# A change to a kernel

A Trainium2 kernel in raw Bass. Each change is traced through the code before it is run; then its result is given, and at the end why.

## The inputs

From the reference program:

~~~python
D_MODEL = 1024
BATCH = 1
SEQ = 256
DEPTH = 1
DEC_BATCH = 8
DEC_SEQ = 16
PAST_LEN = 512
CHUNK = 64
EPS = 1e-6
DN_HEADS = 4
DN_HEAD_DIM = 128
DN_WIDTH = DN_HEADS * DN_HEAD_DIM
DN_CONV = 4
SC_WIDTH = 256
SC_CONV = 3
MEM_LEN = 256
MEM_HEADS = 4
MEM_HEAD_DIM = 64
MEM_WIDTH = MEM_HEADS * MEM_HEAD_DIM
MIX_WIDTH = DN_WIDTH + SC_WIDTH + MEM_WIDTH
N_BRANCH = 3
IN_WIDTH = 4 * DN_WIDTH + 2 * DN_HEADS + 3 * SC_WIDTH + MEM_WIDTH + N_BRANCH * D_MODEL
N_EXPERTS = 32
TOP_K = 4
D_FF = D_MODEL
SWIGLU_ALPHA = 1.702
SWIGLU_LIMIT = 7.0
kernel_name = 'hybrid_deltanet_shortconv_mem_moe_stream_step'
~~~

The reference program's inputs, by name, type and shape:

~~~text
x_prompt: float32 [1, 256, 1024]
x_sample: float32 [8, 16, 1024]
mem_prompt: float32 [1, 256, 1024]
state_dn: float32 [1, 8, 4, 128, 128]
state_dn_conv: float32 [1, 8, 3, 1536]
state_sc_conv: float32 [1, 8, 2, 256]
cache_mem_k: float32 [1, 8, 256, 4, 64]
cache_mem_v: float32 [1, 8, 256, 4, 64]
w_in: float32 [1, 1024, 6152]
dn_conv_w: float32 [1, 4, 1536]
dn_A_log: float32 [1, 4]
dn_dt_bias: float32 [1, 4]
dn_norm_w: float32 [1, 128]
sc_conv_w: float32 [1, 3, 256]
mem_norm_w: float32 [1, 1024]
w_mem_kv: float32 [1, 1024, 512]
w_br: float32 [1, 1024, 1024]
w_o: float32 [1, 1024, 1024]
norm1_w: float32 [1, 1024]
norm2_w: float32 [1, 1024]
w_router: float32 [1, 1024, 32]
b_router: float32 [1, 32]
w_gate: float32 [1, 32, 1024, 1024]
b_gate: float32 [1, 32, 1024]
w_up: float32 [1, 32, 1024, 1024]
b_up: float32 [1, 32, 1024]
w_down: float32 [1, 32, 1024, 1024]
b_down: float32 [1, 32, 1024]
final_norm_w: float32 [1024]
~~~

## The kernel

This version passes the check below. Parts that the changes do not touch are left out, as marked.

~~~python
from contextlib import ExitStack
import concourse.bass as bass
import numpy as np
# ... lines 4 to 9 stand in the diff
ACT = mybir.ActivationFunctionType
AX = mybir.AxisListType
EPS = 1e-6
HEADS = 4
CAP = 64
LIMIT = 7.0
ALPHA = 1.702
LEVELS = (1, 2, 4, 8, 16, 32)
CONST_COLS = {}
# ... lines 19 to 25 stand in the diff
CONST_WIDTH = _at
def constant_table():
    i = np.arange(P)[:, None]
    j = np.arange(P)[None, :]
    table = np.zeros((P, CONST_WIDTH), np.float32)
    def put(name, value):
        a, n = CONST_COLS[name]
        table[:, a:a + n] = value
    put("ident", i == j)
    put("ones", 1.0)
    for name, block in (("prompt", 64), ("sample", 16)):
        put(f"upto_{name}", (i // block == j // block) & (i <= j))
        put(f"block_{name}", i // block == j // block)
    put("before", i < j)
# ... lines 40 to 48 stand in the diff
    KT8 = D // P
    E = A["w_router"].shape[2]
    TILES = 3
    TOK = TILES * P
    NSEQ = A["x_sample"].shape[0]
    LS = A["x_sample"].shape[1]
    MAX_OVER = TOK * 4 // CAP
    NQKV = 12
    LP = 3 + 256
    WP = LP + NSEQ * (3 + LS)
    SP2 = 2 + 256
    WS = SP2 + NSEQ * (2 + LS)
    TRUNK_PIECES = 17
    LAST_TRUNK = [max(n for n in range(TRUNK_PIECES) if n % 4 == s) for s in range(4)]
    ctx = ExitStack()
    with ctx:
        def sb(name, shape, dt=F32):
# ... lines 66 to 93 stand in the diff
        def const(name):
            a, n = CONST_COLS[name]
            return cst[:, a:a + n]
        ident = const("ident")
        ones = const("ones")
        def piece(slot):
# ... lines 100 to 134 left out
        sig = wk[:, 0:1536].rearrange("p (a n) -> p a n", a=4)
        x2 = xn[:, :].rearrange("p (a n) -> p a n", a=3)
        x2T = r1[:, 0:3072].rearrange("p (t n) -> p t n", t=KT8)
        w2b = r1[:, 3072:4096]
        split = rq[:, :].bitcast(BF16).rearrange("p (k a n) -> p k a n", k=3, a=3)
        wr = qm[:, 0:256].rearrange("p (t e) -> p t e", t=KT8)
# ... lines 141 to 162 stand in the diff
            ktr kT qm sc soft pexp pn ptr pT pv ym
# ... lines 164 to 170 stand in the diff
        vlink, plink, mlink, olink = sem("vlink"), sem("plink"), sem("mlink"), sem("olink")
        block = ctx.enter_context(nc.Block())
        win = A["w_in"][0].rearrange("(p t) n -> p t n", t=KT8)
        wbr = A["w_br"][0].rearrange("(k p) n -> p k n", p=P)
        wo = A["w_o"][0].rearrange("(k p) n -> p k n", p=P)
# ... lines 176 to 178 left out
        for half in range(2):
# ... lines 180 to 183 left out
        wg = A["w_gate"][0].rearrange("e (p t) n -> e p t n", t=KT8)
        wu = A["w_up"][0].rearrange("e (p t) n -> e p t n", t=KT8)
        wd = A["w_down"][0].rearrange("e (f p) n -> e p f n", p=P)
# ... lines 187 to 191 left out
        def _(sp_):
            dma = sp_.dma_start
            def through(n):
                if n < 7:
                    sp_.wait_ge(S["pj"], 2 + 4 * n + (1 if n >= 4 else 0))
                elif n < 15:
                    sp_.wait_ge(S["gz"], 12 if n < 11 else 24)
                else:
                    sp_.wait_ge(S["wo"], 3 * (n - 14))
            def trunk_piece(n):
                if n >= 4:
                    through(n - 4)
                dma(piece(n % 4), trunk[n]).then_inc(loaded[n % 4], 16)
            dma(h[:, 0:2, :], A["x_prompt"][0].rearrange("(a p) d -> p a d", p=P)).then_inc(S["x_in"], 16)
            dma(h[:, 2, :], x_s).then_inc(S["x_in"], 16)
            dma(cst[:, :], A["consts"]).then_inc(S["cst"], 16)
            dma(mem, A["mem_prompt"][0].rearrange("(a p) d -> p a d", p=P)).then_inc(S["mem_in"], 16)
            trunk_piece(0)
            dma(cwr[0:24, :], A["state_dn_conv"][0].rearrange("s r c -> (s r) c")).then_inc(S["rows_in"], 16)
            dma(cwr[24:28, :], A["dn_conv_w"][0]).then_inc(S["rows_in"], 16)
            dma(scr[0:16, :], A["state_sc_conv"][0].rearrange("s r c -> (s r) c")).then_inc(S["rows_in"], 16)
            dma(scr[16:19, :], A["sc_conv_w"][0]).then_inc(S["rows_in"], 16)
            for k, name in enumerate(("norm1_w", "norm2_w", "mem_norm_w")):
                dma(norms[:, k * KT8:(k + 1) * KT8], A[name][0].rearrange("(p t) -> p t", t=KT8)).then_inc(S["vec_in"], 16)
            dma(norms[:, 24:25], A["dn_norm_w"][0].rearrange("(p o) -> p o", o=1)).then_inc(S["vec_in"], 16)
            dma(hb[:, 0:4], A["dn_A_log"].partition_broadcast(P).rearrange("p o h -> p (o h)")).then_inc(S["vec_in"], 16)
            dma(hb[:, 4:8], A["dn_dt_bias"].partition_broadcast(P).rearrange("p o h -> p (o h)")).then_inc(S["vec_in"], 16)
# ... lines 219 to 221 left out
            dma(wab[:, :, :], win[:, :, 1536:1544]).then_inc(S["wab_in"], 16)
            trunk_piece(4)
            sp_.wait_ge(S["pjev"], 2)
            for k in range(2):
                dma(outs[5 + k][0, 0].rearrange("(a p) h d -> p a (h d)", p=P),
                    kvp[:, :, 256 * k:256 * k + 256]).then_inc(S["kv_out"], 16)
            dma(kc, A["cache_mem_k"][0].rearrange("s (m p) h d -> p s m (h d)", p=P)).then_inc(S["kc_in"], 16)
            dma(vc, A["cache_mem_v"][0].rearrange("s (m p) h d -> p s m (h d)", p=P)).then_inc(S["vc_in"], 16)
            for n in range(5, 10):
                trunk_piece(n)
            sp_.wait_ge(S["cor"], 4)
            dma(outs[3][0, 0], cor[0:3, :]).then_inc(S["corout"], 16)
            dma(outs[8][0].rearrange("s r c -> (s r) c"), cor[3:27, :]).then_inc(S["corout"], 16)
            dma(outs[4][0, 0], scor[0:2, :]).then_inc(S["out"], 16)
            dma(outs[9][0].rearrange("s r c -> (s r) c"), scor[2:18, :]).then_inc(S["out"], 16)
            sp_.wait_ge(S["ktr"], 9)
            dma(states, A["state_dn"][0].rearrange("s h k v -> k s h v")).then_inc(S["st_in"], 16)
            sp_.wait_ge(S["st_all"], 1)
            dma(outs[2][0, 0].rearrange("h k v -> k h v"), st[:, :, :]).then_inc(S["out"], 16)
            sp_.wait_ge(S["st_all"], 2)
            dma(outs[7][0].rearrange("s h k v -> k s h v"), states).then_inc(S["out"], 16)
            for n in range(10, TRUNK_PIECES):
                trunk_piece(n)
            sp_.wait_ge(S["ym"], 3)
            dma(wr, A["w_router"][0].rearrange("(p t) e -> p t e", t=KT8)).then_inc(S["rout_in"], 16)
            dma(br, A["b_router"].partition_broadcast(P).rearrange("p o e -> p (o e)")).then_inc(S["rout_in"], 16)
            sp_.wait_ge(S["mrg"], 24)
            dma(w2b, A["norm2_w"].partition_broadcast(P).rearrange("p o d -> p (o d)")).then_inc(S["rout_in"], 16)
# ... lines 250 to 279 stand in the diff
            sp_.wait_ge(S["fout"], 48)
            sp_.wait_ge(S["out"], 64)
            sp_.wait_ge(S["kv_out"], 32)
            sp_.wait_ge(S["corout"], 32)
        upto = [const("upto_prompt"), const("upto_prompt"), const("upto_sample")]
        blockones = [const("block_prompt"), const("block_prompt"), const("block_sample")]
# ... lines 286 to 288 left out
        def _(pe):
            mm = nc.tensor.matmul
            def tr(out, in_, n=P):
                return nc.tensor.transpose(out, in_, ident[0:n, 0:n])
            pe.wait_ge(S["cst"], 16)
            for t in range(5):
# ... lines 295 to 297 left out
                src = xs[:, t, :] if t < 3 else xs_mem[:, t - 3, :]
# ... lines 299 to 313 left out
            pe.wait_ge(loaded[0], 16)
# ... lines 315 to 357 left out
            for s in range(9):
                if s >= 8:
                    pe.wait_ge(S["kT"], s - 7)
                for b in range(2):
                    for m in range(2):
                        src = kc[:, s, m, b * P:(b + 1) * P] if s < 8 else kvp[:, m, b * P:(b + 1) * P]
# ... lines 364 to 404 left out
            for t in range(TILES):
                cols = slice(t * P, (t + 1) * P)
# ... lines 407 to 467 left out
                else:
                    pe.wait_ge(S["st_in"], 16)
                    for hh in range(HEADS):
                        o = bank(5)[:, hh * P:(hh + 1) * P]
                        for s in range(NSEQ):
                            c = slice(s * LS, (s + 1) * LS)
                            mm(o[:, c], states[:, s, hh, :], nwk[:, hh, c], start=(s == 0), stop=False,
                               skip_group_check=True)
# ... lines 476 to 482 left out
                    for hh in range(HEADS):
                        o = bank(0)[:, hh * P:(hh + 1) * P]
                        for s in range(NSEQ):
                            c = slice(s * LS, (s + 1) * LS)
                            mm(o[:, c], states[:, s, hh, :], qd[:, hh, c], start=(s == 0), stop=False,
                               skip_group_check=True)
# ... lines 489 to 565 left out
            pe.wait_ge(S["accrd"], 1)
            def gather(n):
                pe.wait_ge(S["P"], n + 1)
# ... lines 569 to 638 stand in the diff
            own = [0]
            def link(ins):
                own[0] += 1
                ins.then_inc(S["tabs"], 1)
# ... lines 643 to 655 left out
            f(cw[:, :], bank(2)[:, 0:374], ACT.Copy).then_inc(S["cwT"], 1)
# ... lines 657 to 722 left out
            for t in range(TILES):
# ... lines 724 to 730 left out
                for n in range(1, len(tile_levels[t])):
                    k = LEVEL_STEPS[t] + n
                    act.wait_ge(S["Yready"], k)
                    f(Ym, bank(7).rearrange("p (h n) -> p h n", h=4), ACT.Copy).then_inc(S["uready"], 1)
                act.wait_ge(S["wkt"], t + 1)
                f(nwk, bank(4).rearrange("p (h n) -> p h n", h=4), ACT.Copy, scale=-1.0).then_inc(S["nwk"], 1)
                if t < 2:
                    for b in range(2):
                        act.wait_ge(S["u"], 2 * t + b + 1)
                        f(um[64 * b:64 * b + 64, :, :], bank(5)[64 * b:64 * b + 64, :].rearrange("p (h n) -> p h n", h=4),
                          ACT.Copy).then_inc(S["uev"], 1)
                    act.wait_ge(S["snew"], 2 * t + 2)
                else:
                    act.wait_ge(S["u"], 5)
                    f(uT, bank(5).rearrange("p (h n) -> p h n", h=4), ACT.Copy).then_inc(S["utr"], 1)
                    act.wait_ge(S["u"], 6)
                    f(um, bank(2).rearrange("p (h n) -> p h n", h=4), ACT.Copy).then_inc(S["uev"], 1)
# ... lines 748 to 753 left out
            for k in range(24):
# ... lines 755 to 757 left out
                f(sig[:, k % 4, :], bank(2 * (k % 4))[:, 0:TOK], ACT.Sigmoid).then_inc(S["gsig"], 1)
# ... lines 759 to 765 left out
            for k, dst in enumerate((bg, bu)):
                last = f(dst[:, 0:256], bank(6)[:, 256 * k:256 * k + 256], ACT.Copy)
            last.then_inc(S["bT"], 1)
            act.wait_ge(S["lgx"], 1)
            f(rt[2], rt[1], ACT.Exp).then_inc(S["lgx"], 1)
            act.wait_ge(S["gtr"], 1)
# ... lines 772 to 801 stand in the diff
            last.then_inc(S["fss"], 1)
            act.wait_ge(S["frt"], 1)
            f(small[:, 46:49], small[:, 40:43], ACT.Sqrt).then_inc(S["frt"], 1)
        @block.vector
        def _(dve):
            v = nc.vector
            own = [0]
            def link(ins):
                own[0] += 1
                ins.then_inc(vlink, 1)
# ... lines 812 to 815 left out
            v.tensor_scalar(small[:, 40:45], small[:, 40:45], 1.0 / D, EPS, ALU.mult, ALU.add).then_inc(S["ss"], 1)
            dve.wait_ge(S["rt5"], 1)
            link(v.reciprocal(small[:, 52:57], small[:, 46:51]))
            for t in range(5):
                src, dst = (h[:, t, :], xs[:, t, :]) if t < 3 else (mem[:, t - 3, :], xs_mem[:, t - 3, :])
                v.tensor_scalar(dst, src, small[:, 52 + t:53 + t], None, ALU.mult).then_inc(S["xs"], 1)
# ... lines 822 to 855 left out
            for c in range(NQKV):
# ... lines 857 to 860 left out
                for j in range(1, 4):
                    ins = v.scalar_tensor_tensor(out=conv_acc[:, 0:n], in0=xp[:, c, j:j + n], scalar=cwv[:, c, 24 + j:25 + j],
# ... lines 863 to 902 left out
            v.tensor_copy(gv[:, :, 4:8], small[:, 144:156].rearrange("p (a k) -> p a k", a=3)).then_inc(S["gates"], 1)
# ... lines 904 to 920 left out
            for t in range(TILES):
                cols = slice(t * P, (t + 1) * P)
# ... lines 923 to 994 left out
                v.tensor_scalar(osq, bv4(1), 1.0 / P, EPS, ALU.mult, ALU.add).then_inc(S["onorm"], 1)
# ... lines 996 to 998 left out
                v.tensor_tensor(dg[:, :, cols], dg[:, :, cols], oS, ALU.mult).then_inc(S["yd"], 1)
            for k in range(24):
                half, c, b = k // 12, k // 3 % 4, k % 3
# ... lines 1002 to 1005 left out
                if b == 0:
                    ins = v.tensor_tensor(dst, sig[:, k % 4, :], z, ALU.mult)
                else:
                    link(v.tensor_tensor(sig[:, k % 4, :], sig[:, k % 4, :], z, ALU.mult))
                    dve.wait_ge(S["mrg"], k)
                    ins = v.tensor_tensor(dst, dst, sig[:, k % 4, :], ALU.add)
                ins.then_inc(S["mrg"], 1)
            for k in range(2):
                for a in range(TILES):
                    n = 3 * k + a
                    dve.wait_ge(S["wo"], n + 1)
                    v.tensor_tensor(h[:, a, 512 * k:512 * k + 512], h[:, a, 512 * k:512 * k + 512], bank(n),
                                    ALU.add).then_inc(S["hadd"], 1)
            dve.wait_ge(S["ss2"], 1)
            v.tensor_scalar(small[:, 40:43], small[:, 40:43], 1.0 / D, EPS, ALU.mult, ALU.add).then_inc(S["rt2"], 1)
# ... lines 1021 to 1026 left out
            for a in range(TILES):
                dve.wait_ge(S["x2tr"], a + 1)
                v.tensor_copy(x2T[:, :, a * P:(a + 1) * P], bank(2 * a, 2).rearrange("p (t n) -> p t n", t=KT8))\
                    .then_inc(S["x2T"], 1)
            dve.wait_ge(S["wo"], 6)
            link(v.tensor_copy(split[:, 0, :, :], x2))
            link(v.tensor_tensor(x2, x2, split[:, 0, :, :], ALU.subtract))
# ... lines 1034 to 1039 stand in the diff
            top = small[:, 216:240].rearrange("p (a k) -> p a k", a=3)
            for a in range(TILES):
                last = v.max(top[:, a, :], lg[:, a, :])
            link(last)
            be = lambda x: x.to_broadcast([P, 3, E])
# ... lines 1045 to 1053 left out
            link(v.tensor_tensor(t4_, t4_, be(small[:, 244:247].unsqueeze(2)), ALU.is_le))
            link(v.tensor_tensor(t4_, t4_, t3, ALU.mult))
            link(v.tensor_tensor(mask, mask, t4_, ALU.add))
            v.tensor_tensor(t1, lg, be(top[:, :, 0:1]), ALU.subtract).then_inc(S["lgx"], 1)
            dve.wait_ge(S["lgx"], 2)
# ... lines 1059 to 1066 stand in the diff
            link(v.tensor_tensor(t1, t1, mask, ALU.mult))
            link(v.tensor_scalar(pos[:, :, 0:E], t1, -1.0, None, ALU.add))
            cnt = t2[:, 0, :]
            nb = t2[:, 1, :]
# ... lines 1071 to 1079 left out
            link(v.tensor_tensor(big, const("rounds").unsqueeze(2).to_broadcast([P, MAX_OVER, E]),
                                 end.unsqueeze(1).to_broadcast([P, MAX_OVER, E]), ALU.is_ge))
# ... lines 1082 to 1084 left out
            link(v.tensor_tensor(lst[:, 1, :], const("rounds"), lst[:, 1, :], ALU.subtract))
            v.tensor_scalar(shift[:, :], lst[:, 1, :], 1.0, float(CAP), ALU.add, ALU.mult)
            v.tensor_scalar(over[0:1, 1:1 + MAX_OVER], lst[0:1, 0, :], float(E - 1), None, ALU.min)
            v.tensor_copy(over[0:1, 0:1], end[0:1, E - 1:E]).then_inc(S["overx"], 1)
            dve.wait_ge(S["bdm"], 1)
            dve.wait_ge(S["bT"], 1)
# ... lines 1091 to 1150 stand in the diff
            dve.wait_ge(S["frt"], 2)
            dve.wait_ge(S["fw_in"], 16)
            link(v.reciprocal(small[:, 52:55], small[:, 46:49]))
# ... lines 1154 to 1160 stand in the diff
        'norm1_w', 'norm2_w', 'w_router', 'b_router', 'w_gate', 'b_gate', 'w_up', 'b_up', 'w_down', 'b_down',
        'final_norm_w']
_OUTS = [(1, 256, 1024), (8, 16, 1024), (1, 1, 4, 128, 128), (1, 1, 3, 1536), (1, 1, 2, 256), (1, 1, 256, 4, 64),
         (1, 1, 256, 4, 64), (1, 8, 4, 128, 128), (1, 8, 3, 1536), (1, 8, 2, 256)]
# ... lines 1165 to 1175 left out
    for i, shape in enumerate(_OUTS):
# ... lines 1177 to 1180 left out
~~~

## The check

Each version is built for the chip and then run in the instruction-level simulator with its race detector on. The run must end, and the outputs must be finite and agree with the reference within bounds. A version can fail by a data race, a semaphore race, a deadlock, NaN or inf, wrong values, a read of memory that it has not written, or a refusal by the build. The simulator fills memory that was never written with NaN and refuses most reads of bytes that still belong to an earlier tile.

## Change 1, to the kernel above

~~~diff
--- before.py
+++ after.py
@@ -4,6 +4,7 @@
 from concourse import mybir
 P = 128
 F32 = mybir.dt.float32
+F32R = mybir.dt.float32r
 BF16 = mybir.dt.bfloat16
 I32 = mybir.dt.int32
 ALU = mybir.AluOpType
@@ -19,7 +20,7 @@
 _at = 0
 for _name, _n in (
     ("ident", P), ("ones", P), ("upto_prompt", P), ("upto_sample", P), ("block_prompt", P), ("block_sample", P),
-    ("before", P), *((f"level{s}", P) for s in LEVELS), ("seq", 8), ("slots", CAP), ("rounds", 24), ("offsets", 5),
+    ("before", P), *((f"level{s}", P) for s in LEVELS), ("seq", 8), ("slots2", 2 * CAP), ("fold", CAP), ("rounds", 24),
 ):
     CONST_COLS[_name] = (_at, _n)
     _at += _n
@@ -40,9 +41,9 @@
     for s in LEVELS:
         put(f"level{s}", (i // (2 * s) == j // (2 * s)) & (i // s % 2 == 1) & (j // s % 2 == 0))
     put("seq", i // 16 == np.arange(8)[None, :])
-    put("slots", np.arange(CAP)[None, :])
+    put("slots2", np.arange(2 * CAP)[None, :] % CAP)
     put("rounds", np.arange(24)[None, :])
-    put("offsets", CAP * np.arange(1, 6)[None, :])
+    put("fold", i % CAP == np.arange(CAP)[None, :])
     return table
 def build(nc, A):
     D = A["x_prompt"].shape[2]
@@ -66,28 +67,64 @@
             return ctx.enter_context(nc.sbuf_tensor("sb_" + name, shape, dt))
         def sem(name):
             return ctx.enter_context(nc.semaphore("s_" + name))
-        ring = sb("ring", [P, 6, 4096])
-        h = sb("h", [P, TILES, D])
-        xn = sb("xn", [P, 3072])
-        r1 = sb("r1", [P, NQKV * WP])
-        rq = sb("rq", [P, 4608])
-        dg = sb("dg", [P, HEADS, TOK])
-        sbb = sb("sbb", [P, 2, TOK])
-        sp = sb("sp", [P, 2, WS])
-        mq = sb("mq", [P, 2, TOK])
-        qm = sb("qm", [P, 2048])
-        kvp = sb("kvp", [P, 2, 512])
-        wk = sb("wk", [P, 2048])
-        cw = sb("cw", [P, 12 * 28 + 2 * 19])
-        co = sb("co", [P, 12 * 27 + 2 * 18])
-        scor = sb("scor", [18, 256])
-        cst = sb("cst", [P, CONST_WIDTH])
-        st = sb("st", [P, HEADS, P])
-        wab = sb("wab", [P, KT8, 8])
-        norms = sb("norms", [P, 3 * KT8 + 1])
-        hb = sb("hb", [P, 8])
-        small = sb("small", [P, 256])
-        over = sb("over", [1, 1 + MAX_OVER], I32)
+        slab_words = 53056
+        slab_at = (nc.sbuf_base + 31) // 32 * 32
+        sb("slab", [P, slab_words])
+        at = {}
+        cursor = [0]
+        def lay(name, shape, dt=F32, over=None, skip=0):
+            words = int(np.prod(shape[1:]))
+            words = (words + 7) // 8 * 8
+            if over is None:
+                at[name] = cursor[0]
+                cursor[0] += words
+                assert cursor[0] <= slab_words, (name, cursor[0])
+            else:
+                at[name] = at[over] + skip
+            return nc.alloc_sbuf_tensor_at("sb_" + name, shape, dt, offset=slab_at + 4 * at[name])
+        ring = lay("ring", [P, 6, 4096])
+        h = lay("h", [P, TILES, D])
+        r1 = lay("r1", [P, NQKV * WP])
+        xn = lay("xn", [P, 3072])
+        rq = lay("rq", [P, 4608])
+        dg = lay("dg", [P, HEADS, TOK])
+        sbb = lay("sbb", [P, 2, TOK])
+        sp = lay("sp", [P, 2, WS])
+        qm = lay("qm", [P, 2048])
+        kvp = lay("kvp", [P, 2, 512])
+        wk = lay("wk", [P, 2048])
+        mq = lay("mq", [P, 2, TOK])
+        st = lay("st", [P, HEADS, P])
+        cw = lay("cw", [P, 12 * 28 + 2 * 19])
+        co = lay("co", [P, 12 * 27 + 2 * 18])
+        scor = lay("scor", [18, 256])
+        cst = lay("cst", [P, CONST_WIDTH])
+        wab = lay("wab", [P, KT8, 8])
+        norms = lay("norms", [P, 3 * KT8 + 1])
+        hb = lay("hb", [P, 8])
+        small = lay("small", [P, 256])
+        over = lay("over", [1, 1 + MAX_OVER], I32)
+        pos = lay("pos", [P, 3, E], over="scor")
+        gate = lay("gate", [P, 3, E], over="scor", skip=96)
+        shift = lay("shift", [P, MAX_OVER], over="scor", skip=192)
+        w_hi = [lay(f"w_hi{k}", [P, 2048], F32R, over="dg", skip=2048 * k) for k in range(2)]
+        w_lo = [lay(f"w_lo{k}", [P, 2048], F32R, over="dg", skip=4096 + 2048 * k) for k in range(2)]
+        assert at["dg"] + 8192 <= at["mq"]
+        xparts = lay("xparts", [P, KT8, P], F32R, over="r1")
+        hparts = lay("hparts", [P, 8, P], F32R, over="r1", skip=1024)
+        g_sb = lay("g_sb", [P, 1024], over="r1", skip=2048)
+        u_sb = lay("u_sb", [P, 1024], over="r1", skip=3072)
+        y_sb = lay("y_sb", [P, 1024], over="r1", skip=4096)
+        hg = lay("hg", [P, 512], over="r1", skip=5120)
+        hu = lay("hu", [P, 512], over="r1", skip=5632)
+        sg = lay("sg", [P, 512], over="r1", skip=6144)
+        pgT = lay("pgT", [P, TOK], over="r1", skip=6656)
+        onehot = lay("onehot", [P, 3, 2, CAP], BF16, over="r1", skip=7040)
+        onehot_g = lay("onehot_g", [P, 3, 2, CAP], over="r1", skip=7232)
+        assert at["r1"] + 7616 <= at["rq"]
+        fw = lay("fw", [P, 1024], over="st")
+        outb = lay("outb", [P, 2, 1024], over="r1", skip=2048)
+        assert at["st"] + 1024 <= at["scor"]
         ps = ctx.enter_context(nc.psum_tensor("ps", [P, 8 * 512], F32))
         def bank(b, n=1):
             return ps[:, b * 512:(b + n) * 512]
@@ -141,22 +178,19 @@
         br = qm[:, 256:256 + E]
         lg = qm[:, 288:384].rearrange("p (a e) -> p a e", a=3)
         rt = [qm[:, 384 + 96 * k:480 + 96 * k].rearrange("p (a e) -> p a e", a=3) for k in range(6)]
-        pos = sb("pos", [P, 3, E + 1])
-        gate = sb("gate", [P, 3, E + 1])
-        shift = sb("shift", [P, MAX_OVER])
-        bg = mq[:, 0, 0:256 + 8]
-        bu = mq[:, 1, 0:256 + 8]
+        bg = mq[:, 0, 0:256]
+        bu = mq[:, 1, 0:256]
         gT = dg[0:E, 3, :]
         bd = dg[0:E, :, :].rearrange("p a n -> p (a n)")[:, 0:D]
-        onehot = sbb[:, 0, 0:96].bitcast(BF16).rearrange("p (a c) -> p a c", a=3)
-        onehot_g = sbb[:, 1, 0:192].rearrange("p (a c) -> p a c", a=3)
         brow = wk[:, 0:512].rearrange("p (b r n) -> p b r n", b=2, r=2)
-        xg, hg, hu, sg, hTt, yT = (r1[:, k * 512:(k + 1) * 512] for k in range(6))
-        pgT = r1[0:CAP, 3072:3072 + TOK]
-        y = r1[0:CAP, 3584:4608]
-        fw = xn[:, 0:1024]
-        outb = xn[:, 1024:3072].rearrange("p (a n) -> p a n", a=2)
-        hacc = h
+        halves = 4
+        def stream(kind, n):
+            if isinstance(n, int) and n < E:
+                return {"gate": max(12 * n - 4, 0), "up": 12 * n + 4, "down": 12 * n + (12 if n < E - 1 else 8)}[kind]
+            return {"gate": 12 * n - 4, "up": 12 * n + 4, "down": 12 * n + 12}[kind]
+        def stream_over(kind, n):
+            return 12 * n + {"gate": 0, "up": 4, "down": 8}[kind]
+        MATS = ("gate", "up", "down")
         names = """cst x_in mem_in rows_in vec_in wab_in kc_in vc_in st_in rout_in bdn_in
             ss rt5 rs5 xs xtr xT cwtr cwT wabstep pj pjev pads conv silu sc_in sc_done
             sq nsum nadd nsqrt norm co cotr cor kv_out corout
@@ -164,7 +198,7 @@
             gates gcum gex gbr cumb dexp dmul kk kkev tok tokev lv Fready Yready Gready wkt nwk u uev utr uready oT oev osum onorm snew st_upd um yd st_all
             ab abx abl abg
             gp gz gsig mrg wo hadd ss2 rt2 x2 x2tr x2T lgm lgx sel posm posx brt bT gtr gT bdm  overx
-            P xg xgev pgt pgtev mgate hg sgm mup hh dn ytev ytr yev acc accrd used
+            P Pg xg xhi xlo gev gT2 hg sgm uev uT2 hf hhi hlo yev pgt pgtev acc accrd hi lo used
             fw_in fss frt fo fout out tabs""".split()
         S = {n: sem(n) for n in dict.fromkeys(names)}
         loaded = [sem(f"loaded{k}") for k in range(6)]
@@ -250,30 +284,39 @@
             dma(bd, A["b_down"][0]).then_inc(S["bdn_in"], 16)
             for k, name in enumerate(("b_gate", "b_up")):
                 dma(brow[:, k, :, :], A[name][0].rearrange("(r e) (f p) -> (e f) r p", r=2, p=P)).then_inc(S["bdn_in"], 16)
-            def expert_pieces(item, expert, first):
-                for s in range(6):
-                    w = (wg, wu, wd)[s // 2]
-                    if not first:
-                        sp_.wait_ge(S["used"], 6 * item + (s - 5))
-                    elif s < 4:
-                        through(LAST_TRUNK[s])
-                    elif s == 4:
-                        sp_.wait_ge(S["out"], 64)
-                    src = w[bass.ds(expert, 1), :, 4 * (s % 2):4 * (s % 2) + 4, :] if not isinstance(expert, int) \
-                        else w[expert:expert + 1, :, 4 * (s % 2):4 * (s % 2) + 4, :]
+            weights = {"gate": wg, "up": wu, "down": wd}
+            def matrix(kind, expert, free=None):
+                for k in range(2):
+                    if free is not None:
+                        sp_.wait_ge(S["lo"], free + 2 * k)
+                    s = 2 * MATS.index(kind) + k
+                    src = weights[kind][bass.ds(expert, 1), :, 4 * k:4 * k + 4, :]
                     dma(ring[:, s, :], src.rearrange("e p t n -> p (e t) n")).then_inc(loaded[s], 16)
-            expert_pieces(0, 0, True)
+            through(LAST_TRUNK[0])
+            through(LAST_TRUNK[1])
+            matrix("gate", 0)
+            through(LAST_TRUNK[2])
+            through(LAST_TRUNK[3])
+            matrix("up", 0)
+            sp_.wait_ge(S["out"], 64)
+            matrix("down", 0)
             sp_.wait_ge(S["accrd"], 1)
-            dma(fw, A["final_norm_w"].partition_broadcast(P)).then_inc(S["fw_in"], 16)
-            with sp_.Fori(1, E) as e:
-                expert_pieces(e, e, False)
+            dma(fw[:, :], A["final_norm_w"].partition_broadcast(P)).then_inc(S["fw_in"], 16)
+            matrix("gate", 1, stream("gate", 0) + 2)
+            matrix("up", 1, stream("up", 0) + 2)
+            with sp_.Fori(1, E - 1) as e:
+                matrix("gate", e + 1, stream("gate", e) + 2)
+                matrix("down", e, stream("down", e - 1) + 2)
+                matrix("up", e + 1, stream("up", e) + 2)
+            matrix("down", E - 1, stream("down", E - 2) + 2)
             sp_.wait_ge(S["overx"], 1)
             n_over = sp_.value_load(over[0:1, 0:1], min_val=0, max_val=MAX_OVER)
             with sp_.If(n_over > 0):
                 with sp_.Fori(0, MAX_OVER) as i:
                     with sp_.If(n_over > i):
                         expert = sp_.value_load(over[0:1, bass.ds(i + 1, 1)], min_val=0, max_val=E - 1)
-                        expert_pieces(i + E, expert, False)
+                        for kind in MATS:
+                            matrix(kind, expert, stream_over(kind, i + E - 1) + 2)
             for t in range(TILES):
                 sp_.wait_ge(S["fo"], t + 1)
                 dma(yp[t] if t < 2 else ys, outb[:, t % 2, :]).then_inc(S["fout"], 16)
@@ -569,70 +612,91 @@
                 for t in range(KT8):
                     for a in range(TILES):
                         for k in range(3):
-                            last = mm(bank(0)[:, t * CAP:(t + 1) * CAP], split[:, k, a, t::KT8], onehot[:, a, :],
+                            last = mm(bank(6, 2)[:, t * P:(t + 1) * P], split[:, k, a, t::KT8],
+                                      onehot[:, a, :, :].rearrange("p r c -> p (r c)"),
                                       start=(a == 0 and k == 0), stop=(a == TILES - 1 and k == 2))
                 last.then_inc(S["xg"], 1)
-            def mlp(n, m, e_next):
-                pe.wait_ge(S["xgev"], m + 1)
-                for half in range(2):
-                    pe.wait_ge(loaded[half], ld(n, half))
-                    for t in range(4):
-                        for f in range(8):
-                            last = mm(bank(1)[:, f * CAP:(f + 1) * CAP], ring[:, half, t * 1024 + f * P:t * 1024 + (f + 1) * P],
-                                      xg[:, (4 * half + t) * CAP:(4 * half + t + 1) * CAP],
-                                      start=(half == 0 and t == 0 and f == 0), stop=(half == 1 and t == 3),
-                                      skip_group_check=True)
+            def product(q0, b, x):
+                for j in range(halves):
+                    pe.wait_ge(S["lo"], q0 + j + 1)
+                    for i in range(2):
+                        k = 2 * j + i
+                        for c in range(2):
+                            cols = slice(1024 * i + 512 * c, 1024 * i + 512 * c + 512)
+                            mm(bank(b + c), x[:, k, :], w_hi[j % 2][:, cols], start=(k == 0), stop=False)
+                            last = mm(bank(b + c), x[:, k, :], w_lo[j % 2][:, cols], start=False, stop=(k == 7))
                     last.then_inc(S["used"], 1)
+            def turned(b, src, done):
+                for f in range(8):
+                    last = mm(bank(b)[:, f * CAP:(f + 1) * CAP], src[:, f * P:(f + 1) * P], const("fold"), start=True, stop=True)
+                last.then_inc(done, 1)
+            def gate_product(n, q0):
+                pe.wait_ge(S["xlo"], n + 1)
+                product(q0, 0, xparts)
+            def gate_turned(n):
+                pe.wait_ge(S["gev"], n + 1)
+                turned(4, g_sb, S["gT2"])
+            def up_turned(n):
+                pe.wait_ge(S["uev"], n + 1)
+                turned(5, u_sb, S["uT2"])
+            def slots_turned(n):
+                pe.wait_ge(S["Pg"], n + 1)
+                pe.wait_ge(S["hg"], n + 1)
                 for a in range(TILES):
-                    last = tr(bank(4)[0:CAP, a * P:(a + 1) * P], onehot_g[:, a, :])
+                    last = tr(bank(4)[:, a * P:(a + 1) * P], onehot_g[:, a, :, :].rearrange("p r c -> p (r c)"))
                 last.then_inc(S["pgt"], 1)
-                for half in range(2):
-                    pe.wait_ge(loaded[2 + half], ld(n, 2 + half))
-                    for t in range(4):
-                        for f in range(8):
-                            last = mm(bank(2)[:, f * CAP:(f + 1) * CAP], ring[:, 2 + half, t * 1024 + f * P:t * 1024 + (f + 1) * P],
-                                      xg[:, (4 * half + t) * CAP:(4 * half + t + 1) * CAP],
-                                      start=(half == 0 and t == 0 and f == 0), stop=(half == 1 and t == 3),
-                                      skip_group_check=True)
-                    last.then_inc(S["used"], 1)
-                if e_next:
-                    gather(m + 1)
-                pe.wait_ge(S["hh"], n + 1)
-                for half in range(2):
-                    pe.wait_ge(loaded[4 + half], ld(n, 4 + half))
-                    for f in range(4):
-                        for c in range(8):
-                            last = mm(bank(3)[:, c * CAP:(c + 1) * CAP], ring[:, 4 + half, f * 1024 + c * P:f * 1024 + (c + 1) * P],
-                                      hTt[:, (4 * half + f) * CAP:(4 * half + f + 1) * CAP],
-                                      start=(half == 0 and f == 0 and c == 0), stop=(half == 1 and f == 3),
-                                      skip_group_check=True)
-                    last.then_inc(S["used"], 1)
+            def down_product(n, q0):
+                pe.wait_ge(S["hlo"], n + 1)
+                product(q0, 2, hparts)
+            def scatter(n):
+                pe.wait_ge(S["yev"], n + 1)
                 pe.wait_ge(S["pgtev"], n + 1)
-                pe.wait_ge(S["ytev"], n + 1)
-                mm(bank(4)[0:CAP, 0:P], yT[:, 0:CAP], ident, start=True, stop=True)
-                for c in range(1, 8):
-                    last = tr(bank(4 + c // 4)[0:CAP, (c % 4) * P:(c % 4 + 1) * P], yT[:, c * CAP:(c + 1) * CAP])
-                last.then_inc(S["ytr"], 1)
-                pe.wait_ge(S["yev"], n + 1)
                 for a in range(TILES):
                     for k in range(2):
                         if a:
                             pe.wait_ge(S["accrd"], 6 * n + 2 * a + k)
-                        mm(bank(6 + k), pgT[:, a * P:(a + 1) * P], y[:, 512 * k:512 * k + 512],
+                        mm(bank(6 + k), pgT[:, a * P:(a + 1) * P], y_sb[:, 512 * k:512 * k + 512],
                            start=True, stop=True).then_inc(S["acc"], 1)
-            def ld(n, s):
-                return 16 * (sum(1 for k in range(TRUNK_PIECES) if s < 4 and k % 4 == s)) + 16 + 16 * n
+            def item(n, first=False, last=False):
+                gate_turned(n)
+                if not first:
+                    pe.wait_ge(S["yev"], n)
+                product(stream("up", n), 2, xparts)
+                if not last:
+                    if not first:
+                        pe.wait_ge(S["accrd"], 6 * n - 5)
+                    gather(n + 1)
+                up_turned(n)
+                if not first:
+                    if not last:
+                        pe.wait_ge(S["xlo"], n + 2)
+                    scatter(n - 1)
+                slots_turned(n)
+                if not last:
+                    gate_product(n + 1, stream("gate", n + 1))
+                down_product(n, stream("down", n))
             gather(0)
-            with pe.Fori(0, E) as e:
-                mlp(e, e, True)
+            gate_product(0, 0)
+            item(0, first=True)
+            with pe.Fori(1, E - 1) as e:
+                item(e)
+            item(E - 1, last=True)
+            scatter(E - 1)
             pe.wait_ge(S["overx"], 1)
             n_over = pe.value_load(over[0:1, 0:1], min_val=0, max_val=MAX_OVER)
             with pe.If(n_over > 0):
                 with pe.Fori(0, MAX_OVER) as i:
                     with pe.If(n_over > i):
-                        pe.wait_ge(S["accrd"], 6 * i + 6 * E + 1)
-                        gather(i + E + 1)
-                        mlp(i + E, i + E + 1, False)
+                        n = i + E
+                        pe.wait_ge(S["accrd"], 6 * n + 1)
+                        gather(n)
+                        gate_product(n, stream_over("gate", n))
+                        gate_turned(n)
+                        product(stream_over("up", n), 2, xparts)
+                        up_turned(n)
+                        slots_turned(n)
+                        down_product(n, stream_over("down", n))
+                        scatter(n)
         @block.scalar
         def _(act):
             f = nc.scalar.activation
@@ -772,30 +836,89 @@
             act.wait_ge(S["x2T"], 3)
             f(gT, bank(1)[0:E, 0:TOK], ACT.Copy).then_inc(S["gT"], 1)
             act.wait_ge(S["accrd"], 1)
-            def gathered(m):
-                act.wait_ge(S["xg"], m + 1)
-                f(xg, bank(0), ACT.Copy).then_inc(S["xgev"], 1)
-            def item(n, m, e_next):
+            def hi(kind, n, q0, j, free=True):
+                s = 2 * MATS.index(kind) + j // 2
+                act.wait_ge(loaded[s], 16 * len(range(s, TRUNK_PIECES, 4)) * (s < 4) + 16 + 16 * n)
+                if free:
+                    act.wait_ge(S["used"], q0 + j - 1)
+                f(w_hi[j % 2][:, :], ring[:, s, 2048 * (j % 2):2048 * (j % 2) + 2048], ACT.Copy).then_inc(S["hi"], 1)
+            def x_hi(n):
+                act.wait_ge(S["xg"], n + 1)
+                f(xparts[:, :, 0:CAP], bank(6, 2).rearrange("p (t c) -> p t c", t=KT8)[:, :, 0:CAP], ACT.Copy).then_inc(S["xhi"], 1)
+            def g_out(n, q0):
+                act.wait_ge(S["used"], q0 + halves)
+                f(g_sb[:, :], bank(0, 2), ACT.Copy).then_inc(S["gev"], 1)
+            def u_out(n, q0):
+                act.wait_ge(S["used"], q0 + halves)
+                f(u_sb[:, :], bank(2, 2), ACT.Copy).then_inc(S["uev"], 1)
+            def y_out(n, q0):
+                act.wait_ge(S["used"], q0 + halves)
+                f(y_sb[:, :], bank(2, 2), ACT.Copy).then_inc(S["yev"], 1)
+            def slots_out(n):
+                act.wait_ge(S["pgt"], n + 1)
+                f(pgT[:, :], bank(4)[:, 0:TOK], ACT.Copy).then_inc(S["pgtev"], 1)
+            def sigmoid(n):
                 act.wait_ge(S["hg"], n + 1)
-                f(sg, hg, ACT.Sigmoid, scale=ALPHA).then_inc(S["sgm"], 1)
-                act.wait_ge(S["pgt"], n + 1)
-                f(pgT, bank(4)[0:CAP, 0:TOK], ACT.Copy).then_inc(S["pgtev"], 1)
-                if e_next:
-                    gathered(m + 1)
-                act.wait_ge(S["used"], 6 * n + 6)
-                f(yT, bank(3), ACT.Copy).then_inc(S["ytev"], 1)
-                act.wait_ge(S["ytr"], n + 1)
-                f(y, bank(4, 2)[0:CAP, :], ACT.Copy).then_inc(S["yev"], 1)
-            gathered(0)
-            with act.Fori(0, E) as e:
-                item(e, e, True)
+                f(sg[:, :], hg[:, :], ACT.Sigmoid, scale=ALPHA).then_inc(S["sgm"], 1)
+            def h_hi(n):
+                act.wait_ge(S["hf"], n + 1)
+                f(hparts[:, :, 0:CAP], hu[:, :].rearrange("p (f c) -> p f c", f=8), ACT.Copy).then_inc(S["hhi"], 1)
+            def item(n, last=False):
+                up, down = stream("up", n), stream("down", n)
+                hi("up", n, up, 1)
+                sigmoid(n)
+                hi("up", n, up, 2)
+                hi("up", n, up, 3)
+                if not last:
+                    gate_ = stream("gate", n + 1)
+                    hi("gate", n + 1, gate_, 0)
+                u_out(n, up)
+                if not last:
+                    x_hi(n + 1)
+                    hi("gate", n + 1, gate_, 1)
+                h_hi(n)
+                slots_out(n)
+                if not last:
+                    hi("gate", n + 1, gate_, 2)
+                    hi("gate", n + 1, gate_, 3)
+                hi("down", n, down, 0)
+                if not last:
+                    g_out(n + 1, gate_)
+                for j in range(1, halves):
+                    hi("down", n, down, j)
+                if not last:
+                    hi("up", n + 1, stream("up", n + 1), 0)
+                y_out(n, down)
+            for j in range(2):
+                hi("gate", 0, 0, j, free=False)
+            x_hi(0)
+            for j in range(2, 4):
+                hi("gate", 0, 0, j)
+            hi("up", 0, stream("up", 0), 0)
+            g_out(0, 0)
+            item(0)
+            with act.Fori(1, E - 1) as e:
+                item(e)
+            item(E - 1, last=True)
             act.wait_ge(S["overx"], 1)
             n_over = act.value_load(over[0:1, 0:1], min_val=0, max_val=MAX_OVER)
             with act.If(n_over > 0):
                 with act.Fori(0, MAX_OVER) as i:
                     with act.If(n_over > i):
-                        gathered(i + E + 1)
-                        item(i + E, i + E + 1, False)
+                        n = i + E
+                        x_hi(n)
+                        for j in range(halves):
+                            hi("gate", n, stream_over("gate", n), j)
+                        g_out(n, stream_over("gate", n))
+                        sigmoid(n)
+                        for j in range(halves):
+                            hi("up", n, stream_over("up", n), j)
+                        u_out(n, stream_over("up", n))
+                        h_hi(n)
+                        slots_out(n)
+                        for j in range(halves):
+                            hi("down", n, stream_over("down", n), j)
+                        y_out(n, stream_over("down", n))
             act.wait_ge(S["fss"], 1)
             for t in range(TILES):
                 last = f(bank(2 * t, 2), h[:, t, :], ACT.Square, accum_out=small[:, 40 + t:41 + t])
@@ -1034,6 +1157,7 @@
             link(v.tensor_copy(split[:, 1, :, :], x2))
             link(v.tensor_tensor(x2, x2, split[:, 1, :, :], ALU.subtract))
             link(v.tensor_copy(split[:, 2, :, :], x2))
+            dve.wait_ge(S["out"], 64)
             dve.wait_ge(S["lgm"], 1)
             link(v.tensor_tensor(lg, bank(7)[:, 0:3 * E].rearrange("p (a e) -> p a e", a=3),
                                  br.unsqueeze(1).to_broadcast([P, 3, E]), ALU.add))
@@ -1059,8 +1183,6 @@
             link(v.tensor_tensor(t2, t2, mask, ALU.mult))
             link(v.tensor_reduce(small[:, 248:251], t2, AX.X, ALU.add))
             link(v.reciprocal(small[:, 252:255], small[:, 248:251]))
-            v.memset(gate[:, :, E:E + 1], 0.0)
-            v.memset(pos[:, :, E:E + 1], -1.0)
             v.tensor_tensor(gate[:, :, 0:E], t2, be(small[:, 252:255].unsqueeze(2)), ALU.mult).then_inc(S["sel"], 1)
             dve.wait_ge(S["posm"], 1)
             link(v.tensor_scalar(t1, bank(0)[:, 0:3 * E].rearrange("p (a e) -> p a e", a=3), 1.0, None, ALU.add))
@@ -1091,60 +1213,118 @@
             for a in range(TILES):
                 last = v.tensor_tensor(h[:, a, :], h[:, a, :], bank(2 + 2 * a, 2), ALU.add)
             last.then_inc(S["accrd"], 1)
-            def place(e, position):
-                v.tensor_tensor(onehot, const("slots").unsqueeze(1).to_broadcast([P, 3, CAP]),
-                                position.to_broadcast([P, 3, CAP]), ALU.is_equal)
-                link_p(v.tensor_tensor(onehot_g, const("slots").unsqueeze(1).to_broadcast([P, 3, CAP]),
-                                       position.to_broadcast([P, 3, CAP]), ALU.is_equal))
-                v.tensor_tensor(onehot_g, onehot_g, gate[:, :, bass.ds(e, 1)].to_broadcast([P, 3, CAP]),
-                                ALU.mult).then_inc(S["P"], 1)
-            state = {}
-            def link_p(ins):
-                ins.then_inc(plink, 1)
-                dve.wait_ge(plink, state["p"])
-            def item(n, e, e_next):
-                biased = lambda b: b[:, bass.ds(e * 8, 8)].unsqueeze(2).to_broadcast([P, 8, CAP])
-                c8 = lambda x: x.rearrange("p (f c) -> p f c", f=8)
-                if e_next is not None:
-                    dve.wait_ge(S["xg"], n + 1)
-                    dve.wait_ge(S["pgt"], n + 1)
-                    state["p"] = n + 2
-                    place(e_next, pos[:, :, bass.ds(e_next, 1)])
-                dve.wait_ge(S["used"], 6 * n + 2)
-                v.tensor_tensor(c8(hg), c8(bank(1)), biased(bg), ALU.add).then_inc(mlink, 1)
+            def place(position):
+                v.tensor_tensor(onehot[:, :, :, :].rearrange("p a r c -> p a (r c)"), slots2,
+                                position.to_broadcast([P, 3, 2 * CAP]), ALU.is_equal).then_inc(S["P"], 1)
+            def place_gated(position, gates, n):
+                og = onehot_g[:, :, :, :].rearrange("p a r c -> p a (r c)")
+                v.tensor_tensor(og, slots2, position.to_broadcast([P, 3, 2 * CAP]), ALU.is_equal).then_inc(plink, 1)
+                dve.wait_ge(plink, n + 1)
+                v.tensor_tensor(og, og, gates.to_broadcast([P, 3, 2 * CAP]), ALU.mult).then_inc(S["Pg"], 1)
+            def lo(kind, q0, j):
+                s = 2 * MATS.index(kind) + j // 2
+                dve.wait_ge(S["hi"], q0 + j + 1)
+                v.tensor_tensor(w_lo[j % 2][:, :], ring[:, s, 2048 * (j % 2):2048 * (j % 2) + 2048],
+                                w_hi[j % 2][:, :].bitcast(F32), ALU.subtract).then_inc(S["lo"], 1)
+            def x_lo(n):
+                dve.wait_ge(S["xhi"], n + 1)
+                v.tensor_tensor(xparts[:, :, CAP:2 * CAP], bank(6, 2).rearrange("p (t c) -> p t c", t=KT8)[:, :, CAP:2 * CAP],
+                                xparts[:, :, 0:CAP].bitcast(F32), ALU.subtract).then_inc(S["xlo"], 1)
+            c8 = lambda x: x.rearrange("p (f c) -> p f c", f=8)
+            biased = lambda b, e: b[:, bass.ds(e * 8, 8)].unsqueeze(2).to_broadcast([P, 8, CAP])
+            def gate_in(n, e):
+                dve.wait_ge(S["gT2"], n + 1)
+                v.tensor_tensor(c8(hg[:, :]), c8(bank(4)), biased(bg, e), ALU.add).then_inc(mlink, 1)
                 dve.wait_ge(mlink, 4 * n + 1)
-                v.tensor_scalar(hg, hg, LIMIT, None, ALU.min).then_inc(S["hg"], 1)
+                v.tensor_scalar(hg[:, :], hg[:, :], LIMIT, None, ALU.min).then_inc(S["hg"], 1)
+            def gate_mul(n):
                 dve.wait_ge(S["sgm"], n + 1)
-                v.tensor_tensor(sg, sg, hg, ALU.mult).then_inc(mlink, 1)
-                dve.wait_ge(S["used"], 6 * n + 4)
-                v.tensor_tensor(c8(hu), c8(bank(2)), biased(bu), ALU.add).then_inc(mlink, 1)
+                v.tensor_tensor(hg[:, :], hg[:, :], sg[:, :], ALU.mult).then_inc(mlink, 1)
+            def up_in(n, e):
+                dve.wait_ge(S["uT2"], n + 1)
+                v.tensor_tensor(c8(hu[:, :]), c8(bank(5)), biased(bu, e), ALU.add).then_inc(mlink, 1)
                 dve.wait_ge(mlink, 4 * n + 3)
-                v.tensor_scalar(hu, hu, -LIMIT, LIMIT, ALU.max, ALU.min).then_inc(mlink, 1)
+                v.tensor_scalar(hu[:, :], hu[:, :], -LIMIT, LIMIT, ALU.max, ALU.min).then_inc(mlink, 1)
                 dve.wait_ge(mlink, 4 * n + 4)
-                v.scalar_tensor_tensor(out=hTt, in0=hu, scalar=1.0, in1=sg, op0=ALU.add, op1=ALU.mult).then_inc(S["hh"], 1)
+                v.scalar_tensor_tensor(out=hu[:, :], in0=hu[:, :], scalar=1.0, in1=hg[:, :], op0=ALU.add, op1=ALU.mult)\
+                    .then_inc(S["hf"], 1)
+            def h_lo(n):
+                dve.wait_ge(S["hhi"], n + 1)
+                v.tensor_tensor(hparts[:, :, CAP:2 * CAP], c8(hu[:, :]), hparts[:, :, 0:CAP].bitcast(F32),
+                                ALU.subtract).then_inc(S["hlo"], 1)
+            def add(n):
                 dve.wait_ge(S["accrd"], 6 * n + 1)
                 for a in range(TILES):
                     for k in range(2):
                         dve.wait_ge(S["acc"], 6 * n + 2 * a + k + 1)
                         o = h[:, a, 512 * k:512 * k + 512]
                         v.tensor_tensor(o, o, bank(6 + k), ALU.add).then_inc(S["accrd"], 1)
-            state["p"] = 1
-            place(0, pos[:, :, 0:1])
-            with dve.Fori(0, E) as e:
-                item(e, e, e + 1)
+            slots2 = const("slots2").unsqueeze(1).to_broadcast([P, 3, 2 * CAP])
+            column = lambda x, e: x[:, :, bass.ds(e, 1)]
+            def item(n, first=False, last=False):
+                if not last:
+                    place(column(pos, n + 1))
+                if not first:
+                    dve.wait_ge(S["pgt"], n)
+                place_gated(column(pos, n), column(gate, n), n)
+                gate_in(n, n)
+                lo("up", stream("up", n), 1)
+                gate_mul(n)
+                lo("up", stream("up", n), 2)
+                lo("up", stream("up", n), 3)
+                if not last:
+                    gate_ = stream("gate", n + 1)
+                    lo("gate", gate_, 0)
+                    x_lo(n + 1)
+                    lo("gate", gate_, 1)
+                up_in(n, n)
+                h_lo(n)
+                if not first:
+                    add(n - 1)
+                if not last:
+                    lo("gate", gate_, 2)
+                    lo("gate", gate_, 3)
+                for j in range(halves):
+                    lo("down", stream("down", n), j)
+                if not last:
+                    lo("up", stream("up", n + 1), 0)
+            dve.wait_ge(S["accrd"], 1)
+            place(column(pos, 0))
+            for j in range(2):
+                lo("gate", 0, j)
+            x_lo(0)
+            for j in range(2, 4):
+                lo("gate", 0, j)
+            lo("up", stream("up", 0), 0)
+            item(0, first=True)
+            with dve.Fori(1, E - 1) as e:
+                item(e)
+            item(E - 1, last=True)
+            add(E - 1)
             n_over = dve.value_load(over[0:1, 0:1], min_val=0, max_val=MAX_OVER)
             with dve.If(n_over > 0):
                 with dve.Fori(0, MAX_OVER) as i:
                     with dve.If(n_over > i):
+                        n = i + E
                         expert = dve.value_load(over[0:1, bass.ds(i + 1, 1)], min_val=0, max_val=E - 1)
-                        dve.wait_ge(S["xg"], i + E + 1)
-                        dve.wait_ge(S["pgt"], i + E)
-                        v.tensor_scalar(small[:, 216:219], pos[:, :, bass.ds(expert, 1)].rearrange("p a o -> p (a o)"),
+                        slot = small[:, 216:219]
+                        v.tensor_scalar(slot, column(pos, expert).rearrange("p a o -> p (a o)"),
                                         shift[:, bass.ds(i, 1)], None, ALU.subtract).then_inc(olink, 1)
                         dve.wait_ge(olink, i + 1)
-                        state["p"] = i + E + 2
-                        place(expert, small[:, 216:219].unsqueeze(2))
-                        item(i + E, expert, None)
+                        place(slot.unsqueeze(2))
+                        place_gated(slot.unsqueeze(2), column(gate, expert), n)
+                        x_lo(n)
+                        for j in range(halves):
+                            lo("gate", stream_over("gate", n), j)
+                        gate_in(n, expert)
+                        gate_mul(n)
+                        for j in range(halves):
+                            lo("up", stream_over("up", n), j)
+                        up_in(n, expert)
+                        h_lo(n)
+                        for j in range(halves):
+                            lo("down", stream_over("down", n), j)
+                        add(n)
             v.memset(small[:, 210:211], 0.0).then_inc(S["fss"], 1)
             dve.wait_ge(S["fss"], 2)
             v.tensor_scalar(small[:, 40:43], small[:, 40:43], 1.0 / D, EPS, ALU.mult, ALU.add).then_inc(S["frt"], 1)
@@ -1154,7 +1334,7 @@
             for t in range(TILES):
                 if t == 2:
                     dve.wait_ge(S["fout"], 32)
-                v.scalar_tensor_tensor(out=outb[:, t % 2, :], in0=h[:, t, :], scalar=small[:, 52 + t:53 + t], in1=fw,
+                v.scalar_tensor_tensor(out=outb[:, t % 2, :], in0=h[:, t, :], scalar=small[:, 52 + t:53 + t], in1=fw[:, :],
                                        op0=ALU.mult, op1=ALU.mult).then_inc(S["fo"], 1)
 _INS = ['x_prompt', 'x_sample', 'mem_prompt', 'state_dn', 'state_dn_conv', 'state_sc_conv', 'cache_mem_k', 'cache_mem_v',
         'w_in', 'dn_conv_w', 'dn_A_log', 'dn_dt_bias', 'dn_norm_w', 'sc_conv_w', 'mem_norm_w', 'w_mem_kv', 'w_br', 'w_o',
~~~

### Trace

1. The diff in order.
- F32R is added. The constants `slots2` and `fold` replace `slots` and `offsets`.
- All SBUF tensors move into one slab through `lay`. `pos`, `gate`, `shift` lie over `scor`; `w_hi`/`w_lo` over `dg`..`wk`; the parts, `g_sb`, `u_sb`, `y_sb`, `hg`, `hu`, `sg`, `pgT`, `onehot*` over `r1`/`xn`; `fw` over `st`.
- New semaphores include `Pg xhi xlo gev gT2 uev uT2 hf hhi hlo hi lo`. `stream` and `stream_over` give their counts.
- SP: `matrix` waits on `lo`. PE: products in quarters, folding turns, and scatter one item late, on banks 0-7.
- ACT: high parts and evacuations. DVE: a wait on `out`, memsets removed, low parts, `add`. The tail uses `fw[:, :]`.

2. Does the slab fit? WP = 3+256+152 = 411, so r1 is 4932, padded to 4936. WS = 402, so `sp` is 808. CONST_WIDTH = 13*128+8+128+64+24 = 1888. Running ends: ring 24576, h 27648, r1 32584, xn 35656, rq 40264, dg 41800, sbb 42568, sp 43376, qm 45424, kvp 46448, wk 48496, mq 49264, st 49776, cw 50152, co 50512, scor 50768, cst 52656, wab 52720, norms 52752, hb 52760, small 53016, over 53048. The slab holds 53056 words, 212224 bytes; about 212,800 are usable. It fits by about 600 bytes.

3. Overlay bounds: dg+8192 = 48456 ≤ mq 48496. r1 starts at 27648; +7616 = 35264, below rq 35656, so `split` survives. `fw` ends at 49264+1024 = 50288, below scor 50512. `pos`+`gate`+`shift` end at 216 of 256 words. `bg`/`bu` in mq stay outside `w_lo1`. All asserts hold.

4. Who still reads the overlaid bytes? `scor` is read by two output DMAs on `out`; four DMAs give 64, and DVE waits `S["out"], 64` before writing `pos`. `st` is covered by SP's wait on `out` 64 before the `fw` DMA. `gT` and `bd` in dg feed the matmuls that DVE evacuates before `accrd` 1, which ACT awaits before `hi`. `lg` and `rt` belong to earlier DVE work. `x2` in xn is last read by the copy into `split[:, 2]`.

5. `kvp` (45424..46448) is overlaid by `w_lo[0]` (44360..46408) and a little of `w_lo[1]`. Its output DMAs raise `kv_out`, and the only printed wait on that is SP's last one. Does DVE's first `lo` race with them? `kv_out` is kept apart from `out`, which is consistent with an earlier waiter but does not prove one. No printed wait on `kv_out` settles it, so I keep it as a possible risk.

6. Quarter counts. gate0 is 0-3, up0 4-7, gate1 8-11, down0 12-15, up1 16-19, gate2 20-23. At the end: gate31 368-371, down30 372-375, up31 376-379, down31 380-383. Overflow n=32 starts at 384. No gap or repeat.
`hi` waits `used >= q-1`, so quarter q-2 with the same `j % 2` is consumed. `lo` waits `hi >= q+1`; `product` waits `lo >= q+1`. Both halves of the double buffer are protected.

7. Ring reuse: `matrix("gate", 1, 2)` waits lo 2 for slot 0 and 4 for slot 1, exactly gate0's halves. At e=1, gate2 waits 10 and 12, down1 14 and 16, up2 18 and 20. At e=30, down30 waits 362 and 364, where down29 is 360-363. down31 waits 374 and 376. Overflow i=0 waits 374, later than gate31 requires, but those increments are unconditional. `loaded` counts are 80+16+16n for slot 0 and 64+16+16n for slots 1-3, matching 5 and 4 trunk pieces.

8. Arithmetic: `k = 2*j + i` agrees with ring slot `j // 2` and offset `2048*(j%2)`. Stationary columns 0-63 are high parts and 64-127 low. `fold` sums rows c and c+64 while transposing; scatter sums both copies through the duplicated one-hot. For up and gate, `d = 8p+t` matches `t::KT8`; down uses `(f p)` on both sides. `start=(k == 0)` occurs once per bank per product, on the `w_hi` matmul. The separate starts in `turned` clear bits and not data, as the Trainium skill's PSUM page says, and every such group is finished in one matmul.

9. PSUM banks. Banks 0,1: PE rewrites after `gev`. Banks 2,3: the up product waits `yev >= n`, and down follows `uev`. Bank 4: `slots_turned` waits `hg`; the next `gate_turned` waits `gev` n+2, which ACT raises after `slots_out(n)`. Bank 5: PE has waited `hlo` before the next `up_turned`. Banks 6,7: `gather(n+1)` waits `accrd >= 6n-5`, all of add(n-2); scatter waits `xlo >= n+2`.
`scatter(31)` has no `accrd` wait at a=0. Could it overwrite add(30)'s input? DVE runs `add(30)` before `lo("down",380,0)`, and PE's down product waits lo 381. Closed.

10. SBUF reuse. `onehot`: place(n+1) follows `x_lo(n)`, which implies `xg`. `onehot_g`: `pgt >= n`. `y_sb`: `y_out(n)` waits down(n), which PE issues after scatter(n-1). `pgT`: `pgt` of n follows scatter(n-1). `hg`: DVE's `mlink` 4n+3 includes `gate_mul`; four increments per item agree with 4n. `hu` is protected by `hhi` for ACT's read and by `hlo`, through `uT2`, for DVE's own. `xparts` is rewritten after `g_out`, `hparts` after `y_out`.

11. Cycle test, item 0: ACT does up quarter 5 before `sigmoid`; DVE does gate_in, lo 5, gate_mul; PE needs only gev and lo. `u_out(0)` needs used 8, and `x_hi(1)` needs gather(1), whose P=2 is already posted. `hi` 9 precedes `h_hi`, and DVE's lo 9 precedes `up_in`. Item 1: scatter(0) needs yev 1, pgtev 1 and DVE's add(0); `add` follows `h_lo(1)`, which needs only uT2 and hhi. PE then does slots_turned, releasing `slots_out`. Last item: no gate stages of a next item on any engine, and the counts skip consistently. No cycle. In overflow n=32, all three engines follow gate, up, down.

12. Operands: `x_lo` takes one PSUM and one SBUF input. F32R tiles are written by ACT or DVE under that dtype and both matmul operands are F32R. The tail squares into banks 0-5 after `fss`, and `outb` is written after all experts.

13. The new schedule's counts, banks and layout all close. The tightest new access, scatter at a=0 after `add(30)`, is closed by the lo 381 wait. The remaining danger is the `kvp` overlay, a possible data race. As no printed line establishes a failure, the forecast is a pass, with that reservation.

Verdict before the run: it passes the check (chance of passing: 69 in 100).

### Result

The version failed with a data race.

~~~text
RaceCondition: Single-core race (core 0)
READ(sb_u_sb_81) without proper synchronization with prior op WRITE(sb_u_sb_81) which is Activation instruction #197, but this READ is only synchronized with Activation instructions through #195.
Prior Instruction I-3148 : ACT Activation wait:S[s_used]>=8 out=[dt.float32@sb_u_sb_81_set:[[1024, 128], [1, 1024]]] in=[dt.float32@ps_set+1024:[[4096, 128], [1, 1024]], 0, 1, 0] func=ActivationFunctionType.Copy  update:S[s_uev]++1
Current Instruction I-1995 :  PE Matmult wait:S[s_uev]>=1 out=[dt.float32@ps_set+2560:[[4096, 128], [1, 64]]] in=[dt.float32@sb_cst_65_set+1800:[[1888, 128], [1, 64]], dt.float32@sb_u_sb_81_set:[[1024, 128], [1, 128]]] start_tensor_calc=True stop_tensor_calc=True tile_size=(128, 128) tile_position=(0, 0) 
~~~

## Trying a fix

The message says that PE reads `u_sb` behind `s_uev>=1`, synchronized only through Activation #195, while the copy from banks 2 and 3 is #197. The name `uev` was already taken: the trunk evacuates `um` with `.then_inc(S["uev"], 1)`, twice for each of the tiles 0 and 1 and once for tile 2. The change adds `uev` again to the names, and `dict.fromkeys` merges the two into one semaphore. It therefore stands at 5 before the experts, so `up_turned(0)` passes its wait for 1 without `u_out(0)`, and later items pass early too. One repair is a count that starts at zero for `u_sb`. Renaming the new one leaves the trunk alone; an offset of 5 would also fit. No other new name repeats a printed one.

~~~diff
--- before.py
+++ after.py
@@ -199,5 +199,5 @@
             ab abx abl abg
             gp gz gsig mrg wo hadd ss2 rt2 x2 x2tr x2T lgm lgx sel posm posx brt bT gtr gT bdm  overx
-            P Pg xg xhi xlo gev gT2 hg sgm uev uT2 hf hhi hlo yev pgt pgtev acc accrd hi lo used
+            P Pg xg xhi xlo gev gT2 hg sgm upev uT2 hf hhi hlo yev pgt pgtev acc accrd hi lo used
             fw_in fss frt fo fout out tabs""".split()
         S = {n: sem(n) for n in dict.fromkeys(names)}
@@ -638,5 +638,5 @@
                 turned(4, g_sb, S["gT2"])
             def up_turned(n):
-                pe.wait_ge(S["uev"], n + 1)
+                pe.wait_ge(S["upev"], n + 1)
                 turned(5, u_sb, S["uT2"])
             def slots_turned(n):
@@ -851,5 +851,5 @@
             def u_out(n, q0):
                 act.wait_ge(S["used"], q0 + halves)
-                f(u_sb[:, :], bank(2, 2), ACT.Copy).then_inc(S["uev"], 1)
+                f(u_sb[:, :], bank(2, 2), ACT.Copy).then_inc(S["upev"], 1)
             def y_out(n, q0):
                 act.wait_ge(S["used"], q0 + halves)
~~~

`upev` starts at zero and rises only in `u_out`, once per item, so `up_turned(n)` waits for exactly its own copy. `u_out(0)` needs only `used` 8, `sigmoid(0)` and high parts whose releases precede that wait, so no cycle appears. One more semaphore should still fit. Later items, the overflow rounds and numerical accuracy were not reached by the failed run; their printed counts close, which leaves a moderate risk. Chance of passing: 87 in 100.

The patched version passed the check.

The run confirms that a separate count for `u_sb` removes the race and that the later items pass the check; the patched version was not run on a chip. The patch cures the fault: `upev` restores the one order intended and gives up nothing of the change. The other place to mend is the wait in `up_turned`, as `n + 6` on `uev`; no run tried that. The three hunks were tested only together.

## Why change 1 failed

The rule that decides this is in the code: one name is one semaphore, and nothing printed restarts its count. `S = {n: sem(n) for n in dict.fromkeys(names)}` silently drops a repeated name, so a wait for `n + 1` guards item n only if nothing but the items' own increments has raised that count.

Before the change `uev` counted only the trunk's copies, and `u_sb` did not exist: DVE read the up product straight from `bank(2)` behind `used`.

On a chip the engines run in parallel and synchronize only through semaphores, as the Trainium skill's architecture page says, so PE may read stale or half-written values; this was not run.

The trace in hindsight. Step 1 went wrong first: it listed "New semaphores include `Pg xhi xlo gev gT2 uev uT2 hf hhi hlo hi lo`" without comparing each with the names already present. The list's context line with `u uev utr` and the trunk's two `.then_inc(S["uev"], 1)` lines were all printed.

Step 9 then leaned on the count with "down follows `uev`". That reason is false, since `up_turned(n)` could pass early. What orders the down product after the copy is `hlo`, raised after `hhi`, whose ACT instruction is issued after `u_out`.

Step 10 listed reuse of other buffers but never traced the first write and read of `u_sb`. Its reason for `xparts`, "rewritten after `g_out`", is also too weak, since the up product reads `xparts` too. Within the schedule `x_hi(n + 1)` is safe because ACT issues it after `u_out(n)`, which waits for that product's `used` count. Step 13's claim that the new counts all close fails with step 1, and so does its "no printed line establishes a failure".

The `kvp` overlay suspected in step 5 is unchanged in the patched version, which the check accepted. The slab sum, quarter numbers and ring waits recount correctly.

To carry over. When a change adds names to a deduplicated semaphore list, search the whole kernel for each name and add its earlier increments to the start value before accepting any `n + 1` wait.
